# A change to a kernel

A Trainium2 kernel in Tile. Each change is traced through the code before it is run; then its result is given, and at the end why.

## The inputs

From the reference program:

~~~python
D_MODEL = 1024
BATCH = 1
SEQ = 1024
DEPTH = 1
CTX_LEN = 256
GRID_W = 64
RET_HEADS = 4
RET_DK = 128
RET_DV = 128
RET_QK = RET_HEADS * RET_DK
RET_V = RET_HEADS * RET_DV
DIFF_HEADS = 4
DIFF_HD = 64
DIFF_DV = 2 * DIFF_HD
DIFF_QK = DIFF_HEADS * 2 * DIFF_HD
DIFF_V = DIFF_HEADS * DIFF_DV
MIX_WIDTH = RET_V + DIFF_V
IN_COLS = 2 * RET_QK + 2 * RET_V + 2 * DIFF_QK + DIFF_V
D_FF = 2816
CONV_WIDTH = 3
CHUNK = 128
Q_BLOCK = 128
ROPE_BASE = 10000.0
EPS = 1e-6
GN_EPS = 1e-5
N_MOD = 6
kernel_name = "hybrid_retention_diffattn_dit_layer"
_drawn_inputs = setup_inputs
def setup_inputs(seed: int = 0) -> dict:
    key = jax.random.key(seed)
    ks = jax.random.split(key, 20)
    f32 = jnp.float32
    D = D_MODEL
    a = 5.0 + jnp.arange(RET_HEADS, dtype=f32)
    base_logit = jnp.log(2.0 ** a - 1.0)
    return {
        "x": jax.random.normal(ks[0], (BATCH, SEQ, D), f32),
        "c": jax.random.normal(ks[1], (BATCH, D), f32),
        "ctx": jax.random.normal(ks[2], (BATCH, CTX_LEN, D), f32),
        "c_ctx": jax.random.normal(ks[3], (D,), f32),
        "w_mod": jax.random.normal(ks[4], (DEPTH, D, N_MOD * D), f32) * (0.5 * D ** -0.5),
        "b_mod": jax.random.normal(ks[5], (DEPTH, N_MOD * D), f32) * 0.02,
        "norm1_g": 1.0 + 0.02 * jax.random.normal(ks[6], (DEPTH, D), f32),
        "w_in": jax.random.normal(ks[7], (DEPTH, D, IN_COLS), f32) * D ** -0.5,
        "ret_decay_logit": base_logit[None, None, :] + 0.1 * jax.random.normal(ks[8], (DEPTH, 2, RET_HEADS), f32),
        "ret_gn_g": 1.0 + 0.02 * jax.random.normal(ks[9], (DEPTH, 2, RET_V), f32),
        "diff_lambda": 0.1 * jax.random.normal(ks[10], (DEPTH, 4, DIFF_HD), f32),
        "diff_subln_g": 1.0 + 0.02 * jax.random.normal(ks[11], (DEPTH, DIFF_V), f32),
        "w_out": jax.random.normal(ks[12], (DEPTH, MIX_WIDTH, D), f32) * MIX_WIDTH ** -0.5,
        "norm2_g": 1.0 + 0.02 * jax.random.normal(ks[13], (DEPTH, D), f32),
        "w_up": jax.random.normal(ks[14], (DEPTH, D, 2 * D_FF), f32) * D ** -0.5,
        "conv_w": jax.random.normal(ks[15], (DEPTH, CONV_WIDTH, 2 * D_FF), f32) * CONV_WIDTH ** -0.5,
        "conv_b": 0.02 * jax.random.normal(ks[16], (DEPTH, 2 * D_FF), f32),
        "w_down": jax.random.normal(ks[17], (DEPTH, D_FF, D), f32) * D_FF ** -0.5,
        "final_g": 1.0 + 0.02 * jax.random.normal(ks[18], (D,), f32),
    }
def setup_inputs(seed=0):
    import zlib
    import numpy as np
    out = dict(_drawn_inputs(seed))
    spreads = {}
    factors = {'norm1_g': 6.214,
     'ret_gn_g': 8.0,
     'diff_lambda': 5.072,
     'diff_subln_g': 8.0,
     'norm2_g': 8.0,
     'conv_b': 8.0,
     'final_g': 2.903}
    for name, (base, spread) in spreads.items():
        noise = np.random.default_rng([zlib.crc32(name.encode()), seed]).standard_normal(out[name].shape)
        drawn = base * np.exp(spread * noise) if base else spread * noise
        out[name] = __import__('jax').numpy.asarray(drawn.astype(out[name].dtype))
    for name, factor in factors.items():
        out[name] = (out[name] * factor).astype(out[name].dtype)
    return out
~~~

## The kernel

This version passes the check below. Parts that the changes do not touch are left out, as marked.

~~~python
import itertools
from contextlib import ExitStack, nullcontext
import concourse.bass as bass
import concourse.tile as tile
from concourse import mybir
from concourse._compat import with_exitstack
F32 = mybir.dt.float32
F32R = mybir.dt.float32r
BF16 = mybir.dt.bfloat16
AF = mybir.ActivationFunctionType
ALU = mybir.AluOpType
AX = mybir.AxisListType
# ... lines 13 to 16 left out
KD = D // P
L = 1024
NT = L // P
# ... lines 20 to 23 left out
H = 4
# ... lines 25 to 51 left out
TAIL = 2
# ... lines 53 to 57 left out
OPS = dict(S="scores", M="least", E="exp", R="ratio", C="combine", T="turn", K="turned", V="values", O="out", Q="square", f="rstd", n="norm", Y="final", h="high", l="low")
TAU = dict(S0=0.6383, M0=1.1607, E0=1.3358, S1=0.0000, M1=0.2496, E1=0.5394, R=1.5264, C=1.9075, T0=2.7282, K0=2.9894, T1=2.0034, K1=2.3845, T2=2.5020, K2=2.8031, V0=3.2166, V1=3.3979, V2=3.4379, O=3.5960, Q=3.7453, f=4.1465, n=4.3243, Y=4.9985, h=5.1177, l=5.1770)
FORCE = (mybir.EngineType.PE, mybir.EngineType.DVE, mybir.EngineType.Activation, mybir.EngineType.SP)
# ... lines 61 to 79 left out
):
# ... lines 81 to 100 left out
    def in_order(start, engines=FORCE, end=None):
        last = {}
        for ins in nc.cur_bb.bb.instructions[start:end]:
            if ins.engine not in engines:
                continue
            if ins.engine in last:
                tc.add_manual_dep(ins, last[ins.engine].name, mybir.DependencyInfo(mybir.DependencyClass.NoSync, mybir.DependencyReason.DATA), reason="order")
            last[ins.engine] = ins
    def passes(ps, lt, rt, first, last, more=False):
        lh, ll = lt
        rh, rl = rt
        mm(ps, lh, rh, start=first, stop=False, skip_group_check=more)
# ... lines 113 to 134 left out
    with ExitStack() as p1:
# ... lines 136 to 143 left out
        ps_a = psl.enter_context(tc.tile_pool(name="psa1", bufs=2, space=PSUM))
        pst = psx.enter_context(tc.tile_pool(name="pst1", bufs=3, space=PSUM))
# ... lines 146 to 191 left out
        def load_rope(kind, eng=nc.sync):
            rtab = rp.tile([P, 2, L], F32, name="rtab")
            eng.dma_start(out=rtab, in_=rope[:, kind])
            return rtab
        def load_kvg(h, g, nm, r0, n, bufs=3):
# ... lines 197 to 203 left out
        def state_step(dst, prev, pu, h, d):
            if prev is None:
                marks["last"] = nc.vector.tensor_copy(dst, pu).ins
            else:
                marks["last"] = nc.vector.scalar_tensor_tensor(out=dst, in0=prev, scalar=cd[:, d * H + h : d * H + h + 1], in1=pu, op0=ALU.mult, op1=ALU.add).ins
# ... lines 209 to 215 left out
        class Step:
# ... lines 217 to 225 left out
            def first_state(self):
# ... lines 227 to 231 left out
                for c in range(NTC):
                    dst = rt.tile([P, P], F32, name="Sf")
                    state_step(dst, prev, pu[:, c, :], self.h, 0)
                    prev = dst
# ... lines 236 to 264 left out
            def turn(self):
                pt = pst.tile([P, P], F32, name="pyt", tag="tr")
                n = len(nc.cur_bb.bb.instructions)
                nc.tensor.transpose(pt, self.y, ident)
                marks["pyt"] = nc.cur_bb.bb.instructions[n:]
                c = self.t % 2 * P
                o = (self.t % 4 - 1) * P
                if self.t >= 4:
                    if c == 0:
                        steps["out"] = rt.tile([P, 2, 2 * P], F32, name="yrf", tag="yr")
                    nc.scalar.copy(steps["out"][:, 0, c : c + P], pt)
# ... lines 276 to 281 left out
                nc.scalar.copy(hi, pt)
                nc.vector.tensor_tensor(out=lo, in0=pt, in1=r32(hi), op=ALU.subtract)
# ... lines 284 to 297 left out
        def states_after(seq, waiting, ask):
            kv = ahead = prev = Sb = None
            for h, c in seq + [(None, None)]:
# ... lines 301 to 306 left out
                if cur is not None:
# ... lines 308 to 314 left out
                    dst = rt.tile([P, P], F32, name="S0", tag="Sf") if cc == 1 else Sb[:, NT - 1 if cc == 0 else cc - 3, :]
                    state_step(dst, prev, pu, hc, 1)
                    prev = dst
# ... lines 318 to 355 left out
        def weight_blocks():
            shared = rp.tile([P, 2, 2, 512], F32, name="g1", tag="rtab")
            g1 = shared[:, 0]
            blocks = {}
            def behind(ins):
                tc.add_manual_dep(ins, marks["pn"].name, mybir.DependencyInfo(mybir.DependencyClass.Sync, mybir.DependencyReason.DATA), reason="later")
# ... lines 362 to 369 left out
            def kept(dst, o):
                nc.gpsimd.dma_start(out=dst, in_=o)
# ... lines 372 to 377 left out
            for c in range(4):
# ... lines 379 to 382 left out
                    load(2, 0, True)
                    load(2, 1, True)
                    yield
                    load(3, 0, True)
                    yield
                wa, wb = blocks[c, 0], blocks.get((c, 1))
                for half in range(2):
                    yield
                    gated(wa, half)
                    if c % 2 and not half:
                        load(c, 1)
                        wb = blocks[c, 1]
                yield
                t1 = er.tile([P, 512], F32, name="t1", tag=("xa", "xb")[c % 2])
                with tc.issue_after(marks["last"]):
                    nc.vector.tensor_tensor(out=t1, in0=wa[:, 1, :], in1=wa[:, 0, :], op=ALU.subtract)
                kept(t1_d[c], t1)
                for half in range(2):
                    yield
                    gated(wb, half)
                kept(w2_d[c], wb)
                yield
                nc.vector.tensor_tensor(out=wa[:, 1, :], in0=wb[:, 1, :], in1=wa[:, 1, :], op=ALU.subtract)
                kept(w13_d[c], wa)
        def natural(wget, lhs, tiles, finish):
            for t in tiles:
                pt = mm_tile("pn")
                for k in range(KD):
                    passes(pt, lhs(t, k), wget(k, 0, 512), k == 0, k == KD - 1)
                    tick()
                finish(t, pt)
        def store_to(dst, func=AF.Copy, scale=1.0, c0=0, center=False):
            def fin(t, pt):
                st = ev.tile([P, 4, P], F32, name="st", bufs=3)
                marks["pn"] = nc.scalar.activation(st.rearrange("p h e -> p (h e)"), pt, func, scale=scale).ins
                if center:
                    mu = ev.tile([P, 32], F32, name="mu")[:, 0:4]
                    nc.vector.tensor_reduce(out=mu, in_=st, axis=AX.X, op=ALU.add)
                    nc.vector.tensor_scalar(out=mu, in0=mu, scalar1=1.0 / P, scalar2=None, op0=ALU.mult)
                    nc.vector.tensor_tensor(out=st, in0=st, in1=mu.unsqueeze(2).to_broadcast([P, 4, P]), op=ALU.subtract)
                nc.sync.dma_start(out=dst(c0 + t), in_=st)
            return fin
        def context_decayed(t, pt):
            for d, row in enumerate((ROW_KF[1], ROW_KB)):
                st = ev.tile([P, 4, P], F32, name="st", bufs=3)
                nc.vector.scalar_tensor_tensor(out=st, in0=pt.rearrange("p (h e) -> p h e", e=P), scalar=RET_SCALE, in1=kd[:, :, d].unsqueeze(2).to_broadcast([P, H, P]), op0=ALU.mult, op1=ALU.mult)
                nc.sync.dma_start(out=kvg_d[0][:, :, row, t, :], in_=st)
        def decayed(xa, h, hf):
            o = er.tile([P, 4, 2, P], F32, name="xq", tag="xhl")
            for d in range(2):
                nc.gpsimd.tensor_tensor(out=o[:, :, d], in0=xa.rearrange("p (t l) -> p t l", l=P), in1=qd[:, h, d].unsqueeze(1).to_broadcast([P, 4, P]), op=ALU.mult)
            nc.sync.dma_start(out=rqk_d[h][:, 4 * hf : 4 * hf + 4, 2:4], in_=o)
        def split_store(src, dst):
            n = src.shape[-1]
            hl = er.tile([P, 2, 512], F32R, name="xhl")
# ... lines 438 to 452 stand in the diff
            if blk == 32:
                split_store(xa, dst[h][:, :, :, c0 : c0 + 512])
            else:
                newest["sp"] = nc.sync.dma_start(out=dst[h][:, 4 * hf : 4 * hf + 4, :], in_=xa.rearrange("p (t l) -> p t l", l=P)).ins
            return xa
        def natural_copy(xa, h, hf):
            pk = pst.tile([P, 4, P], F32, name="pk", tag="tr")
            for i in range(4):
                nc.tensor.transpose(pk[:, i, :], xa[:, i * P : (i + 1) * P], ident)
            for d, row in enumerate((ROW_KF[0], ROW_KB)):
                st = ev.tile([P, 4, P], F32, name="st", bufs=3)
                nc.scalar.activation(st, pk, AF.Copy, scale=kd[:, h, d : d + 1])
                for i in range(2):
                    nc.sync.dma_start(out=kvg_d[1 + 2 * hf + i][:, h, row], in_=st[:, 2 * i : 2 * i + 2, :])
        def transposed(wget, dst, rtab, blk, scale, col0, order, nat=False, also=None):
            todo = []
            for h, hf in order:
                pt = mm_tile("pl")
                for k in range(KD):
                    passes(pt, wget(k, h * P, (h + 1) * P), tuple(hT[a][hf][:, k, :] for a in range(2)), k == 0, k == KD - 1)
# ... lines 473 to 479 stand in the diff
                    todo.append((xa, h, hf))
            for late_one in todo:
                natural_copy(*late_one)
        maccs, newest = {}, {}
        def after(engine):
            return tc.issue_after(newest[engine]) if engine in newest else nullcontext()
        def modulations():
            n_steps = 4 * KD
            wms = {}
            def step_load(n):
                wms[n] = m2p.tile([P, D], F32, name="wm2", bufs=3)
                with after("sp"):
                    nc.sync.dma_start(out=wms[n], in_=w_mod2[n // KD, n % KD])
            done = None
            for n in range(2):
                step_load(n)
            for n in range(n_steps):
                i, k = divmod(n, KD)
                if k == 0:
                    maccs[i] = m2p.tile([P, D], F32, name="macc", bufs=2)
                    nc.gpsimd.memset(maccs[i], 0.0)
                    nc.sync.dma_start(out=maccs[i][0:1, :], in_=rows[:, R_BMOD + (2 + i) * D : R_BMOD + (3 + i) * D])
                if n + 2 < n_steps:
                    step_load(n + 2)
                with after("dve"):
                    nc.vector.scalar_tensor_tensor(out=maccs[i], in0=wms.pop(n), scalar=csil[:, k, 0:1], in1=maccs[i], op0=ALU.mult, op1=ALU.add)
                for _ in range(MOD_TICKS):
                    if done is not None and k > 0:
                        next(done, None)
                    yield
                if k == KD - 1:
                    done = modulated2(i)
            for _ in range(MOD_TICKS):
                yield
            yield from done
        def modulated2(i):
            acc = maccs.pop(i)
            if i in (0, 3):
                dst = g1_d if i == 0 else g2_d
                for n in range(2):
                    pg = pst.tile([P, 512], F32, name="pg", tag="tr")
                    mm(pg, ones, acc[:, n * 512 : (n + 1) * 512], start=True, stop=True)
                    st = ev.tile([P, 512], F32, name="st", bufs=3)
                    nc.scalar.copy(st, pg)
                    nc.sync.dma_start(out=dst[:, n * 512 : (n + 1) * 512], in_=st)
                    yield
            else:
                pg = pst.tile([P, KD, 2], F32, name="pg2", tag="tr")
                for d in range(KD):
                    mm(pg[:, d, :], acc[:, d * P : (d + 1) * P], ones[:, 0:2], start=True, stop=True)
                    yield
                if i == 1:
                    nc.vector.tensor_copy(m2[:, 0, :], pg[:, :, 0])
                else:
                    nc.vector.tensor_scalar(out=m2[:, 1, :], in0=pg[:, :, 0], scalar1=1.0, scalar2=None, op0=ALU.add)
                    nc.vector.tensor_tensor(out=m2[:, 1, :], in0=m2[:, 1, :], in1=cl[:, COL_N2 : COL_N2 + KD], op=ALU.mult)
        by_head = [(h, hf) for h in range(H) for hf in range(2)]
        m2c = p1.enter_context(ExitStack())
        with ExitStack() as p0:
# ... lines 539 to 580 left out
            def modulate(tiles, d, who, hi, lo):
                n = len(tiles) * P
                pt = pst.tile([P, 512], F32, name="pt", tag="tr")
                for i, t in enumerate(tiles):
                    nc.tensor.transpose(pt[:, i * P : (i + 1) * P], t[:, d * P : (d + 1) * P], ident)
                sh = mcol[:, d, 0, who : who + 1]
                a = mcol[:, d, 1, who : who + 1]
                marks["high"] = nc.scalar.activation(hi, pt[:, :n], AF.Identity, scale=a, bias=sh).ins
                tmp = xp.tile([P, 512], F32, name="tmp", bufs=2)
                marks["full"] = nc.vector.tensor_scalar(out=tmp[:, :n], in0=pt[:, :n], scalar1=a, scalar2=sh, op0=ALU.mult, op1=ALU.add).ins
# ... lines 591 to 636 left out
            start = len(nc.cur_bb.bb.instructions)
# ... lines 638 to 733 left out
            in_order(start)
            assert next(halves2, None) is None
            turned_high, turned_full = marks["high"], marks["full"]
# ... lines 737 to 740 left out
        er = p1.enter_context(tc.tile_pool(name="er", bufs=2, reuse_waits="tile"))
        rp = p1.enter_context(tc.tile_pool(name="rp", bufs=1, reuse_waits="tile"))
# ... lines 743 to 752 left out
        rtab = load_rope(1)
# ... lines 754 to 756 left out
        transposed(wg, dk_d, rtab, 32, 1.0, LC, by_head[:3])
        for h in range(H):
            pt = mm_tile("pc")
            for k in range(KD):
                passes(pt[:, :LC], wg(k, h * P, (h + 1) * P), tuple(cT[a][:, k, :] for a in range(2)), k == 0, k == KD - 1)
                if k % 2:
                    tick()
            split_store(pt[:, :LC], dk_d[h][:, :, :, 0:LC])
        transposed(wg, dk_d, rtab, 32, 1.0, LC, by_head[3:])
        wg = stream_block(6)
        natural(wg, ctx_lhs, range(NTC), store_to(dv_row))
        with tc.tile_pool(name="rc0", bufs=1) as r0:
# ... lines 769 to 772 left out
            for dst, c0, n in ((dec, K_REL, H * 2 * P), (qd, K_Q, H * 2 * P), (mk, K_M, 2 * P)):
                nc.sync.dma_start(out=dst, in_=consts[:, c0 : c0 + n].rearrange("p (h d l) -> p h d l", d=2, l=P) if dst is not mk else consts[:, c0 : c0 + n].rearrange("p (d l) -> p d l", d=2))
# ... lines 775 to 802 left out
            nc.scalar.activation(cd, lg, AF.Exp, scale=float(P))
            for h in range(H):
                for d in range(2):
                    l1 = lg[:, d * H + h : d * H + h + 1]
                    nc.scalar.activation(dec[:, h, d, :], dec[:, h, d, :], AF.Exp, scale=l1)
                    nc.vector.tensor_tensor(out=dec[:, h, d, :], in0=dec[:, h, d, :], in1=mk[:, d, :], op=ALU.mult)
                    nc.scalar.activation(qd[:, h, d, :], qd[:, h, d, :], AF.Exp, scale=l1)
                    nc.scalar.activation(kd[:, h, d : d + 1], kd[:, h, d : d + 1], AF.Exp, scale=l1)
        wg = stream_block(1)
        rtab = load_rope(0)
        natural(wg, ctx_lhs, range(NTC), context_decayed)
        transposed(wg, [q[:, :, 1] for q in rqk_d], rtab, 64, RET_SCALE, 0, by_head, True)
        wg = stream_block(0)
        transposed(wg, [q[:, :, 0] for q in rqk_d], rtab, 64, 1.0, 0, by_head, also=decayed)
# ... lines 817 to 823 left out
        rt = rtx.enter_context(tc.tile_pool(name="rt", bufs=2, side="right", reuse_waits="tile"))
# ... lines 825 to 835 left out
        with tc.issue_after(marks["raw"]):
            rtab = load_rope(1)
        transposed(wg, dq_d, rtab, 32, -DIFF_SCALE, 0, by_head[: -TAIL - 2])
        mm_tiles[0] = itertools.cycle([ps_a])
        transposed(wg, dq_d, rtab, 32, -DIFF_SCALE, 0, by_head[-TAIL - 2 : -TAIL])
# ... lines 841 to 844 left out
        def loads(name, bufs=1, **kw):
            return aload.enter_context(tc.tile_pool(name=name, bufs=bufs, side="right", reuse_waits="tile", **kw))
        aq0, ak0, av, aq1, al = (loads(*args) for args in (("aq0",), ("ak0",), ("av", 2), ("aq1",), ("al", 2)))
# ... lines 848 to 853 left out
        class Unit:
            def __init__(self, i):
# ... lines 856 to 860 left out
                self.pa, self.p, self.pt, self.aT = {}, {}, {}, None
# ... lines 862 to 869 left out
            def exp(self, m):
                self.p[m] = al.tile([P, LK], F32, name=f"p{m}")
                self.exp_ins = nc.scalar.activation(self.p[m], self.pa[m][:, :LK], AF.Exp, scale=-1.0, bias=self.mt[:, m : m + 1], accum_out=self.s[:, m : m + 1]).ins
# ... lines 873 to 878 left out
            def turn(self, g):
                self.pt[g] = psa.tile([P, 4, P], F32, name="pt", tag="s", bufs=2)
                for i in range(min(4, NKT - 4 * g)):
                    nc.tensor.transpose(self.pt[g][:, i, :], self.p[0][:, (4 * g + i) * P : (4 * g + i + 1) * P], ident)
            def turned(self, g):
# ... lines 884 to 886 left out
                nc.scalar.copy(self.aT[:, 4 * g : 4 * g + n, :], self.pt[g][:, :n, :])
# ... lines 888 to 904 left out
            def norm(self):
                nc.scalar.activation(self.o, self.o, AF.Copy, scale=self.ss)
# ... lines 907 to 910 left out
            def high(self):
                nc.scalar.activation(self.y, self.py, AF.Copy, scale=self.gain)
            def low(self):
                if self.qt == 3:
                    opb[self.h] = op_tile("b", self.h)
                    nc.scalar.copy(opb[self.h][:, 0, :], yraw("y12", self.h))
                    later.append(dict(out=opb[self.h][:, 1, :], in0=yraw("y12", self.h), in1=r32(opb[self.h][:, 0, :]), op=ALU.subtract))
                if self.qt == 7:
                    s2, y22, y12 = (yraw(n, self.h) for n in ("s2", "y22", "y12"))
                    later.append(dict(out=s2, in0=y22, in1=yraw("s3", self.h), op=ALU.subtract))
                    later.append(dict(out=y12, in0=y12, in1=s2, op=ALU.subtract))
# ... lines 922 to 946 left out
                cur["v"] = av.tile([P, NKT, P], F32, name="va")
                nc.gpsimd.dma_start(out=cur["v"], in_=dv_d[:, h * P : (h + 1) * P].rearrange("(c p) e -> p c e", p=P))
            return dict(cur)
        warm = al.tile([P, 64], F32, name="warm", bufs=1)
        nc.scalar.activation(warm[:, 0:1], nlam, AF.Exp)
        fore = [load(i) for i in range(3)]
        for i in range(3):
            units[i] = Unit(i)
            vars(units[i]).update(fore[i])
        def begin(i, *todo):
            for op in todo:
                units[i].run(op)
                begun.add((i, op))
        class LastQueries:
            def __init__(self, h, hf):
                self.h, self.hf = h, hf
                self.pt = ps_a.tile([P, 512], F32, name="pl", tag="mm")
                self.xa = er.tile([P, 512], F32, name="xa")
                self.xb = er.tile([P, 512], F32, name="xb")
                self.cs, self.sn = (rtab[:, i, hf * 512 : (hf + 1) * 512] for i in range(2))
            def products(self, k0, k1):
                h = self.h
                for k in range(k0, k1):
                    passes(self.pt, wg(k, h * P, (h + 1) * P), tuple(hT[a][self.hf][:, k, :] for a in range(2)), k == 0, k == KD - 1)
            def swapped(self):
                for q in range(4):
                    nc.scalar.activation(self.xb[q * 32 : (q + 1) * 32, :], self.pt[(q ^ 1) * 32 : ((q ^ 1) + 1) * 32, :], AF.Copy, scale=-DIFF_SCALE)
            def cosine(self):
                nc.vector.scalar_tensor_tensor(out=self.xa, in0=self.pt, scalar=-DIFF_SCALE, in1=self.cs, op0=ALU.mult, op1=ALU.mult)
            def sine(self):
                nc.vector.tensor_tensor(out=self.xb, in0=self.xb, in1=self.sn, op=ALU.mult)
                nc.vector.tensor_tensor(out=self.xa, in0=self.xa, in1=self.xb, op=ALU.add)
            def high(self):
                self.hl = er.tile([P, 2, 512], F32R, name="xhl")
                nc.scalar.copy(self.hl[:, 0, :], self.xa)
            def low(self):
                nc.vector.tensor_tensor(out=self.hl[:, 1, :], in0=self.xa, in1=r32(self.hl[:, 0, :]), op=ALU.subtract)
            def store(self):
                c0 = self.hf * 512
                nc.sync.dma_start(out=dq_d[self.h][:, :, :, c0 : c0 + 512].rearrange("m p a l -> (m p) a l"), in_=r32(self.hl))
            def copied(self):
                nc.scalar.activation(self.xa, self.pt, AF.Copy, scale=-DIFF_SCALE)
            def swapped_by_dma(self):
                for q in range(4):
                    nc.sync.dma_start(out=self.xb[q * 32 : (q + 1) * 32, :], in_=self.xa[(q ^ 1) * 32 : ((q ^ 1) + 1) * 32, :])
            def rotated(self):
                self.hl = er.tile([P, 2, 512], F32R, name="xhl")
                hi, lo = (self.hl[:, i, :] for i in range(2))
                return [
                    nc.vector.tensor_tensor(out=self.xa, in0=self.xa, in1=self.cs, op=ALU.mult).ins,
                    nc.vector.tensor_tensor(out=self.xb, in0=self.xb, in1=self.sn, op=ALU.mult).ins,
                    nc.vector.tensor_tensor(out=self.xa, in0=self.xa, in1=self.xb, op=ALU.add).ins,
                    nc.scalar.copy(hi, self.xa).ins,
                    nc.vector.tensor_tensor(out=lo, in0=self.xa, in1=r32(hi), op=ALU.subtract).ins,
                ]
# ... lines 1002 to 1036 stand in the diff
    opp = ctx_y.enter_context(tc.tile_pool(name="opp", bufs=1, reuse_waits="tile"))
    wrS = ExitStack()
    wrp = wrS.enter_context(tc.tile_pool(name="wrp", bufs=7, reuse_waits="tile"))
    def op_tile(tag, k, name=None):
        return opp.tile([P, 2, 512], F32R, name=name or f"op{tag}{k}", tag=f"{tag}{k}")
    def op_tiles(tag, name):
        return [op_tile(tag, k, f"{name}{k}") for k in range(4)]
    PLACES = dict(s2=0, s3=2, y12=4, y22=6)
    raw_tiles = {}
    def yraw(n, k):
        key = n, k // 2
        if key not in raw_tiles:
            raw_tiles[key] = opp.tile([P, 2, 512], F32, name=f"{n}{k // 2}", tag=f"r{PLACES[n] + k // 2}")
        return raw_tiles[key][:, k % 2, :]
    opb, later = {}, []
    u_ops, v_ops, a_ops = {}, {}, {}
    def first_weights():
        srcs = [(u_ops, "u", c, w13_d[c][:, 0, :]) for c in range(4)] + [(v_ops, "v", c, w2_d[c][:, 0, :]) for c in range(4)]
        raws = []
        for i in range(len(srcs) + 3):
            k = i // 2
            if i < len(srcs):
                if i % 4 == 0:
                    yraw("s3", k)
                    nc.gpsimd.dma_start(out=raw_tiles["s3", k // 2], in_=yr_d[1][:, k : k + 2])
                if i % 2 == 0:
                    a_ops[k] = op_tile("a", k, "y11o")
                    nc.gpsimd.dma_start(out=a_ops[k], in_=yr_d[0][:, k])
                raws.append(wrp.tile([P, 512], F32, name="woraw"))
                nc.gpsimd.dma_start(out=raws[i], in_=srcs[i][3])
            if i >= 4 and i % 2 == 0:
                s3 = yraw("s3", k - 2)
                for a in range(2):
                    part = r32(a_ops[k - 2][:, a, :])
                    later.append(dict(out=s3, in0=(part, s3)[a], in1=(s3, part)[a], op=(ALU.subtract, ALU.add)[a]))
            if i >= 3:
                ops, tag, c, _ = srcs[i - 3]
                o = ops[c] = op_tile(tag, c)
                nc.scalar.copy(o[:, 0, :], raws[i - 3])
                later.append(dict(out=o[:, 1, :], in0=raws[i - 3], in1=r32(o[:, 0, :]), op=ALU.subtract))
            yield
    def next_op():
        if later:
            nc.gpsimd.tensor_tensor(**later.pop(0))
    prep = first_weights()
    with ExitStack() as p2:
        gap = p2.enter_context(tc.tile_pool(name="gap", bufs=1, reuse_waits="tile")).tile([P, GAP], F32, name="gap")
        at = p2.enter_context(tc.tile_pool(name="at", bufs=2, reuse_waits="tile"))
        psa = p2.enter_context(tc.tile_pool(name="psa", bufs=1, space=PSUM, reuse_waits="tile"))
        start = len(nc.cur_bb.bb.instructions)
        order = sorted(TAU.items(), key=lambda it: it[1] % 1.0)
        emitted = {}
        for n in range(n_units + 8):
            if 2 < n < n_units:
                units[n] = Unit(n)
                vars(units[n]).update(fore[n])
            for op, t in order:
                u = n - int(t)
                if 0 <= u < n_units and (u, op) not in begun:
                    emitted[u, op] = len(nc.cur_bb.bb.instructions)
                    units[u].run(op)
                if op == "f" and 8 <= n < n_units + 4:
                    next(prep, None)
                    with tc.issue_after(units[u].pool_ins.ins):
                        for _ in range(1 + (n > 18)):
                            next_op()
            if n == 5:
                first_aT.close()
                ak.append(loads("ak1"))
            if n + 3 < n_units:
                with tc.issue_after(units[n - 5].pool_ins.ins) if n >= 5 else nullcontext():
                    fore.append(load(n + 3))
        in_order(start)
        def between(first, ins, then):
            first, then = (nc.cur_bb.bb.instructions[emitted[k]] for k in (first, then))
# ... lines 1112 to 1118 stand in the diff
    while later:
        next_op()
    aload.close()
    wrS.close()
    ctx_r = ctx.enter_context(ExitStack())
    wst = ctx_r.enter_context(tc.tile_pool(name="wst", bufs=2, side="right"))
    wop = ctx_r.enter_context(tc.tile_pool(name="wop", bufs=6, side="right"))
    def split_op(src):
        hi = wop.tile([P, 4, P], F32R, name="whi")
        lo = wop.tile([P, 4, P], F32R, name="wlo")
        nc.scalar.copy(hi, src)
        nc.vector.tensor_tensor(out=lo, in0=src, in1=r32(hi), op=ALU.subtract)
        return hi, lo
    def raw_load(name, src, pool=None):
        o = (pool or wst).tile([P, KD, P], F32, name=name)
        nc.sync.dma_start(out=o, in_=src)
        return o
    def product(ps, op, tt, first):
        hi, lo = op
        for k in range(4):
            passes(ps, (hi[:, k, :], lo[:, k, :]), (tt[k][:, 0, :], tt[k][:, 1, :]), first and k == 0, k == 3, not first)
            tick()
    rawp = ExitStack()
    x1hp = rawp.enter_context(tc.tile_pool(name="x1h", bufs=1, side="right"))
    rwp = rawp.enter_context(tc.tile_pool(name="rwp", bufs=1, side="right"))
    x1lS = ExitStack()
    x1lp = x1lS.enter_context(tc.tile_pool(name="x1l", bufs=1, side="right"))
    xo = x1lS.enter_context(tc.tile_pool(name="xo", bufs=1, side="right"))
    x1 = [(x1lp if t < 4 else x1hp).tile([P, D], F32, name=f"x1_{t}") for t in range(NT)]
    raw0 = rwp.tile([P, KD, 512], F32, name="raw0")
    sm2 = rwp.tile([P, 64], F32, name="sm2")
    def x1_load(ts):
        for t in ts:
            nc.sync.dma_start(out=x1[t], in_=x[t * P : (t + 1) * P, :])
    C = 512
    left, right = slice(0, C), slice(C, D)
    def squared(t, c):
        nc.sync.dma_start(out=x1_d[t][:, c], in_=x1[t][:, c])
        sq = xo.tile([P, 512], BF16, name="sq2", bufs=2)
        first = c == (left if t < 4 else right)
        col = sm2[:, t : t + 1] if first else sm2[:, NT + t : NT + t + 1]
        nc.scalar.activation(sq, x1[t][:, c], AF.Square, scale=float(D) ** -0.5, accum_out=col)
        if first:
            nc.vector.tensor_scalar(out=col, in0=col, scalar1=EPS, scalar2=None, op0=ALU.add)
    def norm2(t):
        squared(t, right if t < 4 else left)
        rs = sm2[:, t : t + 1]
        nc.vector.tensor_tensor(out=rs, in0=rs, in1=sm2[:, NT + t : NT + t + 1], op=ALU.add)
        nc.gpsimd.tensor_tensor(out=rs, in0=rs, in1=mhalf[:, :1], op=ALU.pow)
        src = x1[t]
        if t >= 4:
            x1[t] = opp.tile([P, D], F32, name=f"xs{t}", tag=f"w{t - 4}")
        return nc.vector.tensor_scalar(out=x1[t], in0=src, scalar1=rs, scalar2=None, op0=ALU.mult).ins
    def turned(hf, d, raw, on_act):
        pt = turn_tile[0]()
        for i in range(4):
            nc.tensor.transpose(pt[:, i * P : (i + 1) * P], x1[4 * hf + i][:, d * P : (d + 1) * P], ident)
        if on_act:
            nc.scalar.activation(raw, pt, AF.Identity, scale=m2[:, 1, d : d + 1], bias=m2[:, 0, d : d + 1])
        else:
            nc.vector.tensor_scalar(out=raw, in0=pt, scalar1=m2[:, 1, d : d + 1], scalar2=m2[:, 0, d : d + 1], op0=ALU.mult, op1=ALU.add)
# ... lines 1180 to 1197 left out
    with ExitStack() as p3:
        psr = p3.enter_context(tc.tile_pool(name="psr", bufs=1, space=PSUM, side="right", reuse_waits="tile"))
        pso = p3.enter_context(tc.tile_pool(name="pso", bufs=1, space=PSUM, reuse_waits="tile"))
        def others(name):
            return [(psr if r < 2 else pso).tile([P, C], F32, name=f"{name}{r}", tag=f"o{r}") for r in range(4)]
        def out_product(ps, r, y, w, first):
            rs = slice(r * P, (r + 1) * P)
            for k in range(4):
                passes(ps, (y[k][:, 0, rs], y[k][:, 1, rs]), (w[k][:, 0, :], w[k][:, 1, :]), first and k == 0, k == 3, not first)
# ... lines 1207 to 1212 left out
        def c_ops(n):
            o = [wst.tile([P, 2, C], F32R, name=n, tag=("wra", "wrb")[k % 2]) for k in range(4)]
# ... lines 1215 to 1217 left out
        def raw_sums(n, tag):
            o = [wop.tile([P, C], F32, name=n, tag=tag) for _ in range(4)]
# ... lines 1220 to 1227 left out
        for r in range(2):
            psr.tile([P, C], F32, name="spare", tag=f"o{r}")
        w22raw, t1raw = raw_sums("w22", "whi"), raw_sums("t1", "wlo")
        x1_load(range(4))
        t2raw = [wop.tile([P, C], F32, name="t2", tag=("whi", "wlo")[k % 2]) for k in range(4)]
        for k in range(4):
            nc.vector.tensor_tensor(out=t2raw[k], in0=w22raw[k], in1=t1raw[k], op=ALU.subtract)
        chain = [psr.tile([P, C], F32, name=f"oc{r}", tag=f"c{r}") for r in (3, 0, 1, 2)]
# ... lines 1236 to 1286 left out
        for r in (3, 0, 1, 2):
            out_product(chain[r], r, y22o, t4o, False)
            added = to_x1(4 + r, left, chain[r])
            if r != 3:
                tc.add_manual_dep(scaled, added.name, mybir.DependencyInfo(mybir.DependencyClass.NoSync, mybir.DependencyReason.DATA), reason="order")
# ... lines 1292 to 1295 left out
        ordered = len(nc.cur_bb.bb.instructions)
# ... lines 1297 to 1304 left out
    pst = pstS.enter_context(tc.tile_pool(name="pst3", bufs=2, space=PSUM, side="right", reuse_waits="tile"))
# ... lines 1306 to 1349 left out
        return (next(bank_cycle) if pool is None else pool).tile([P, 512], F32, name=name, tag="bank")
# ... lines 1351 to 1369 left out
    chain, second, first, fifth, third = {}, {}, {}, {}, {}
    ops = [combined(j) for j in range(NSUM)]
    for ins in nc.cur_bb.bb.instructions[ordered:]:
        if ins.engine == mybir.EngineType.Pool:
            tc.add_manual_dep(ins, last_scaled.name, mybir.DependencyInfo(mybir.DependencyClass.Sync, mybir.DependencyReason.DATA), reason="later")
    split_ahead = []
    beside(turned1(), 0.5, -2.5)
    for j in range(NPRE):
# ... lines 1378 to 1381 left out
        if j < 2:
            split_ahead += [split_op(ops[i][("p5", "p3")[j]]) for i in range(NSUM)]
            first[j] = first_sum(chain[j], second[j])
# ... lines 1385 to 1398 left out
    with ExitStack() as p4:
# ... lines 1400 to 1402 left out
        def conv_middle(u, idx):
            t = up.tile([P, L], F32, name="tconv", bufs=4)
            nc.scalar.activation(t, u, AF.Identity, scale=conv_tap(1, idx), bias=cl[:, COL_CB + idx : COL_CB + idx + 1])
# ... lines 1406 to 1412 left out
        held = {}
# ... lines 1414 to 1430 left out
        class Block:
            def __init__(self, j):
# ... lines 1433 to 1437 left out
                if j in first:
                    self.ua, self.third, self.fifth = first[j], third[j], fifth[j]
# ... lines 1440 to 1446 left out
            def begin(self):
                j = self.j
                if j >= NPRE:
                    self.chain, second[j] = bank("chain"), bank("second")
                    product(self.chain, self.op("p1"), B11, True)
                    product(second[j], self.op("p2"), B21, True)
                if j not in first:
                    self.ua = first_sum(self.chain, second[j])
                self.ub = up.tile([P, L], F32, name="ub")
# ... lines 1456 to 1469 left out
            def seventh_out(self):
                copied = nc.scalar.copy(self.ub[:, 512:], self.chain).ins
                return copied, nc.vector.tensor_tensor(out=self.ub[:, 512:], in0=self.fifth, in1=self.ub[:, 512:], op=ALU.add).ins
# ... lines 1473 to 1476 left out
            def middle(self, other):
                self.sixth()
                copied = self.sixth_out()
                if self.j == 3:
                    with tc.issue_after(copied):
# ... lines 1482 to 1484 left out
                with tc.issue_after(copied) if self.j < 6 else nullcontext():
# ... lines 1486 to 1493 left out
                copied, added = self.seventh_out()
                if late:
                    with tc.issue_after(copied):
# ... lines 1497 to 1499 left out
            def end(self):
# ... lines 1501 to 1521 left out
        start = len(nc.cur_bb.bb.instructions)
        b0, b1 = Block(0), Block(1)
        b0.begin()
        b1.begin()
# ... lines 1526 to 1567 left out
        in_order(start, FORCE[:3])
        last, blk = b2, b3
        for j in range(3, NF):
            if j + 1 < NF:
                raws.append(up_load(j + 1))
            if j > 3:
                blk = Block(j)
            blk.begin()
            last.end()
            if j > 3:
                last.left()
            blk.middle(last)
            last = blk
        last.end()
# ... lines 1582 to 1586 left out
        def step(pd, a, b, first, last, more=False, ts=range(4)):
            for t in ts:
                passes(pd[t], tuple(g[:, t * P : (t + 1) * P] for g in a), b, first, last, more)
        c1 = [bank(f"c1_{t}", psB if t < 2 else psC) for t in range(4)]
        c2 = [bank(f"c2_{t}", psA) for t in range(4)]
        for m in range(2):
            pa = flat(raw_load("wra", a_d[0][m].rearrange("p c (a b) -> p (c a) b", b=P)))
            pb = wst.tile([P, KD, P], F32, name="wrb")
            for r in range(2):
                nc.sync.dma_start(out=pb[:, 4 * r : 4 * r + 4, :], in_=w_down[2 * m + r][:, :C].rearrange("p (a b) -> p a b", b=P))
            pb = flat(pb)
            for i, cc in enumerate((c1, c2)):
                step(cc, split1(pa[:, i * C : (i + 1) * C]), split1(pb[:, i * C : (i + 1) * C]), m == 0, False)
# ... lines 1600 to 1606 left out
    with ExitStack() as p5:
# ... lines 1608 to 1610 left out
        slots = itertools.cycle(("wra", "wrb"))
        def a_pair(i, m, n=2, alone=False):
# ... lines 1613 to 1615 left out
            raw = flat(raw)[:, : n * C]
            if alone:
                return [split1(raw[:, c * C : (c + 1) * C]) for c in range(n)]
            o = dop.tile([P, 2, 2 * C], F32R, name="ghl")
            nc.scalar.copy(o[:, 0, : n * C], raw)
            nc.vector.tensor_tensor(out=o[:, 1, : n * C], in0=raw, in1=r32(o[:, 0, : n * C]), op=ALU.subtract)
            return [tuple(o[:, a, c * C : (c + 1) * C] for a in range(2)) for c in range(n)]
        def less(o, a, b):
            nc.vector.tensor_tensor(out=o, in0=a, in1=b, op=ALU.subtract)
        def resident(dtype):
            return wres.tile([P, C], dtype, name="W", bufs=4 * M)
# ... lines 1627 to 1629 left out
        for m in range(2, M + 2):
            m %= M
            for r, c in ((0, 0), (1, 0), (0, 1), (1, 1)):
                W[m, r, c] = resident(F32)
                nc.sync.dma_start(out=W[m, r, c], in_=w_down[2 * m + r][:, c * C : (c + 1) * C])
# ... lines 1635 to 1649 left out
        halves = [slice(0, C), slice(C, D)]
# ... lines 1651 to 1653 left out
        def add_to(pd, r, c):
            for t in range(4):
                dst = acc[4 * r + t][:, halves[c]]
                nc.vector.tensor_tensor(out=dst, in0=pd[t], in1=dst, op=ALU.add)
        def x1_half(t, c):
            xt = fin.tile([P, C], F32, name="x1t", bufs=4)
            nc.sync.dma_start(out=xt, in_=x1_d[t][:, halves[c]])
            return xt
        def gated(t, c, src=None, xt=None):
            if xt is None:
                xt = x1_half(t, c)
            dst = acc[t][:, halves[c]]
            nc.vector.tensor_tensor(out=dst, in0=dst if src is None else src, in1=g2bc[:, halves[c]], op=ALU.mult)
            nc.vector.tensor_tensor(out=dst, in0=dst, in1=xt, op=ALU.add)
        def squared(t, c):
            jk = fin.tile([P, C], BF16, name="jk", bufs=2)
# ... lines 1670 to 1712 left out
        start = len(nc.cur_bb.bb.instructions)
        def times_gate(src):
            o = fin.tile([P, C], F32, name="gtd", bufs=4)
            nc.vector.tensor_tensor(out=o, in0=src, in1=g2bc[:, C:], op=ALU.mult)
            return o
        def right_half(t, o):
            dst = acc[t][:, C:]
            nc.vector.tensor_tensor(out=dst, in0=o, in1=dst, op=ALU.add)
            squared(t, 1)
        def gained(r):
            dst = acc[r][:, C:]
            nc.vector.tensor_tensor(out=dst, in0=dst, in1=fg[:, C:], op=ALU.mult)
        products = [times_gate(pd) for pd in c1]
        def rows_first(m):
            if m == 0:
                for t in range(4):
                    right_half(4 + t, products[t])
# ... lines 1730 to 1743 left out
        def finished(r):
            nc.scalar.activation(acc[r][:, C:], acc[r][:, C:], AF.Copy, scale=sm4[:, r, 0:1])
            (nc.scalar if r == 7 else nc.sync).dma_start(out=out[r * P : (r + 1) * P, C:], in_=acc[r][:, C:])
            scaled(r, 0, C)
# ... lines 1748 to 1756 left out
        in_order(start)
def shape_constants():
# ... lines 1759 to 1771 left out
    for kind, hd in ((0, 128), (1, 64)):
# ... lines 1773 to 1775 left out
        cs, sn = np.cos(ang).astype(f).T, np.sin(ang).astype(f).T
        reps = P // hd
        rope[:, kind, 0] = np.concatenate([cs, cs] * reps, axis=0)
        rope[:, kind, 1] = np.concatenate([-sn, sn] * reps, axis=0)
# ... lines 1780 to 1822 left out
~~~

## The check

Each version is built for the chip and then run in the instruction-level simulator with its race detector on. The run must end, and the outputs must be finite and agree with the reference within bounds. A version can fail by a data race, a semaphore race, a deadlock, NaN or inf, wrong values, a read of memory that it has not written, or a refusal by the build. The simulator fills memory that was never written with NaN and refuses most reads of bytes that still belong to an earlier tile. Tile gives a tile its slot at its first write; tiles of one tag take their slots in the order in which the code first writes them, while other ready work may be reordered; a deadlock over slots is found when the kernel is built.

## Change 1, to the kernel above

~~~diff
--- before.py
+++ after.py
@@ -438,15 +438,20 @@
             nc.scalar.copy(hl[:, 0, :n], src)
             nc.vector.tensor_tensor(out=hl[:, 1, :n], in0=src, in1=r32(hl[:, 0, :n]), op=ALU.subtract)
             newest["sp"] = nc.sync.dma_start(out=dst.rearrange("m p a l -> (m p) a l"), in_=r32(hl[:, :, :n])).ins
-        def rotated(pt, dst, rtab, blk, scale, col0, h, hf):
+        def rotated(pt, dst, rtab, blk, scale, col0, h, hf, cosine_first=False):
             xa = er.tile([P, 512], F32, name="xa")
             xb = er.tile([P, 512], F32, name="xb")
+            cs = rtab[:, 0, hf * 512 : (hf + 1) * 512]
+            sn = rtab[:, 1, hf * 512 : (hf + 1) * 512]
+            def cosine():
+                nc.vector.scalar_tensor_tensor(out=xa, in0=pt, scalar=scale, in1=cs, op0=ALU.mult, op1=ALU.mult)
+            if cosine_first:
+                cosine()
             for q in range(P // blk):
                 o = (q ^ 1) * blk
                 nc.scalar.activation(xb[q * blk : (q + 1) * blk, :], pt[o : o + blk, :], AF.Copy, scale=scale)
-            cs = rtab[:, 0, hf * 512 : (hf + 1) * 512]
-            sn = rtab[:, 1, hf * 512 : (hf + 1) * 512]
-            nc.vector.scalar_tensor_tensor(out=xa, in0=pt, scalar=scale, in1=cs, op0=ALU.mult, op1=ALU.mult)
+            if not cosine_first:
+                cosine()
             nc.vector.tensor_tensor(out=xb, in0=xb, in1=sn, op=ALU.mult)
             newest["dve"] = nc.vector.tensor_tensor(out=xa, in0=xa, in1=xb, op=ALU.add).ins
             c0 = col0 + hf * 512
@@ -473,7 +478,7 @@
                     tick()
                     if len(todo) == 2 and k == 1:
                         natural_copy(*todo.pop(0))
-                xa = rotated(pt, dst, rtab, blk, scale, col0, h, hf)
+                xa = rotated(pt, dst, rtab, blk, scale, col0, h, hf, (h, hf) == by_head[-TAIL - 1] and blk == 32 and not col0)
                 if also:
                     also(xa, h, hf)
                 if nat:
@@ -1002,35 +1007,38 @@
         begun = set()
         start = len(nc.cur_bb.bb.instructions)
         qa, qb = [LastQueries(*by_head[i]) for i in (-2, -1)]
-        begin(0, "S1", "M1", "E1")
+        begin(0, "S1", "M1")
         qa.products(0, 2)
         for ins in marks["pyt"]:
             tc.add_manual_dep(ins, nc.cur_bb.bb.instructions[-1].name, mybir.DependencyInfo(mybir.DependencyClass.NoSync, mybir.DependencyReason.DATA), reason="order")
-        qa.products(2, 4)
-        begin(0, "S0", "M0")
-        qa.products(4, KD)
+        qa.products(2, 3)
+        begin(0, "E1", "S0", "M0")
+        qa.products(3, 4)
+        begin(1, "S1")
         begin(0, "E0")
-        qa.cosine()
-        qa.swapped()
+        begin(1, "M1", "E1")
         begin(0, "R", "C")
+        qa.products(4, 6)
+        begin(1, "S0", "M0")
+        qa.products(6, KD)
+        qa.copied()
+        begin(1, "E0")
+        qa.swapped_by_dma()
+        begin(2, "S1")
         qb.products(0, 2)
-        begin(1, "S1", "M1")
-        qa.sine()
-        begin(1, "E1")
-        qa.high()
+        begin(2, "M1")
+        begin(1, "R", "C")
+        begin(2, "E1", "S0")
         qb.products(2, 4)
-        begin(1, "S0", "M0")
-        qa.low()
+        begin(2, "M0")
+        rotation = qa.rotated()
         qa.store()
-        begin(1, "E0")
-        qb.products(4, 6)
-        begin(2, "S1", "M1")
-        qb.products(6, KD)
+        qb.products(4, KD)
         qb.copied()
-        begin(2, "E1", "S0")
-        in_order(start, FORCE[:3])
         qb.swapped_by_dma()
+        end = len(nc.cur_bb.bb.instructions)
         rotation = qb.rotated()
+        in_order(start, FORCE[:3], end)
         qb.store()
         psl.close()
     ctx_y = ctx.enter_context(ExitStack())
@@ -1112,7 +1120,9 @@
             assert first.engine == ins[0].engine == then.engine
             for one, two in zip([first, *ins], [*ins, then]):
                 tc.add_manual_dep(two, one.name, mybir.DependencyInfo(mybir.DependencyClass.NoSync, mybir.DependencyReason.DATA), reason="order")
-        between((2, "M0"), rotation[:2], (3, "M1"))
+        between((3, "M1"), rotation[1:2], (2, "R"))
+        first = nc.cur_bb.bb.instructions[emitted[3, "M1"]]
+        tc.add_manual_dep(first, rotation[0].name, mybir.DependencyInfo(mybir.DependencyClass.NoSync, mybir.DependencyReason.DATA), reason="order")
         between((3, "C"), rotation[2:3], (1, "f"))
         between((2, "K0"), rotation[3:4], (1, "n"))
         between((5, "M1"), rotation[4:], (4, "R"))
~~~

### Trace

1. The diff, hunk by hunk.
 - `rotated` gains `cosine_first`. It touches `xa`, `xb`, the PSUM tile `pt` and `rtab`.
 - `transposed` sets that flag for one block.
 - The opening sequence is reordered. Units 0 to 2 (`S/M/E/R/C`) interleave with `qa` and `qb`; `qa` uses `copied`, `swapped_by_dma` and `rotated`; `in_order` gets an `end` before `qb.rotated()`.
 - The manual edges change. `rotation[0]` goes before (3,"M1"), and `rotation[1]` goes between (3,"M1") and (2,"R").

2. When does `cosine_first` fire? `TAIL = 2` and `by_head` has 8 entries, so `by_head[-3]` is (2,1). With `blk == 32` and `col0 == 0`, only the `dq_d` call matches. The `dk_d` calls have `col0 = LC`, and the `rqk_d` calls have `blk` 64. `cs` and `sn` are now bound before use in both branches. The DVE product and the ACT copies both only read `pt`, and they write different tiles. The Trainium skill's PSUM page says two engines reading one bank still collide; the kernel relies on Tile, which serializes same-bank pairs in either order. `xa` and `xb` have separate tags, so swapping their first writes leaves the order within each tag intact.

3. `qa` values. `copied` writes `xa = scale * pt`. `swapped_by_dma` writes `xb[q*32:(q+1)*32]` from `xa[(q^1)*32:...]` for q = 0..3, which covers all 128 partitions. Then `xa *= cs`, `xb *= sn`, `xa += xb`, `hi` and `lo`. The old path had `pt * scale * cs` plus the swapped product; the terms are the same up to rounding. The in-place `xa *= cs` overwrites what the four DMAs read, and Tile records that hazard from the tile accesses. `hl` is created in `rotated()`, and `qa.store()` comes after it. `low` and `high` are not called again. The list returned for `qa` is overwritten by the `qb` list, which is the one the edges use.

4. Operand legality. The swaps are SBUF to SBUF with matching shape and dtype on SP. The DVE two-input ops start at partition 0 on both sides. `copied` reads PSUM on ACT and writes fp32 SBUF. Nothing here is illegal.

5. Slots in `er` (bufs 2). The `xa` order is (2,0), (2,1), `qa`, `qb`. `qa.xa` is first written by `copied`, after `split_store` of (2,0) is emitted. `qb.xa` follows (2,1). For `xhl`, `qa.hl` follows the store of (2,0) and `qb.hl` that of (2,1). `ps_a` has two buffers; `qb.products(0, 2)` needs the tile of (2,1), whose readers are all emitted earlier. These waits point backwards in emission order.

6. Score tiles. Could the interleave ask for a slot before its release? The printed lines omit the pool of the early scores. With 1280 keys a tile is 3 banks, so two slots is the tight assumption. S1(0) takes a and S0(0) takes b. S1(1) needs E1(0), emitted before S0(0). S0(1) needs E0(0), emitted after S1(1) and before S0(1). S1(2) needs E1(1), already emitted. S0(2) needs E0(1), emitted before `begin(2, "S1")`. All six close. In the loop, S1(3) needs E1(2), which is begun, and S0(3) at 3.6383 needs E0(2) at 3.3358.

7. `p` tiles (`al`, bufs 2). E1(2) reuses the slot of p1(0), whose last use is C(0), emitted before `qa.products(4, 6)`. E0(1) takes the second p0 slot. E0(2) runs at 2 + 1.3358 = 3.3358, after T0(0) at 2.7282. R(1) and C(1) are emitted after E1(1) and E0(1), so no unwritten sum is read.

8. Does the loop repeat or skip an op? `begun` holds S1, M1, E1, S0, M0, E0, R and C for units 0 and 1, and S1, M1, E1, S0 and M0 for unit 2. The loop skips exactly those. The first remaining ops are T1(0) at 2.0034, then K1(0), T2(0), and at n = 3 E0(2), R(2) and C(2). Nothing is lost.

9. Do the keys of `emitted` exist? (2,"M0") is now begun and would give a KeyError, but the diff no longer asks for it. (3,"M1"), (2,"R"), (3,"C"), (1,"f"), (2,"K0"), (1,"n"), (5,"M1") and (4,"R") are all emitted in the loop. The pair M1 and R with a DVE op already stands in `between((5, "M1"), rotation[4:], (4, "R"))`, so the engine assert holds.

10. Cycles from the edges. M1(3) is at 3.2496 and R(2) at 3.5264, so `rotation[1]` fits forward. C(3) at 4.9075 then `rotation[2]` then f(1) at 5.1465. K0(2) at 4.9894 then `rotation[3]` then n(1) at 5.3243. `rotation[4]` sits between 5.2496 and 5.5264. `rotation[0]` needs `qb.copied` and the swap DMAs, all emitted earlier. Because `end` is taken before `qb.rotated()`, the first chain does not bind these five.

11. Could space freed from `er` or `rp` make a loop tile wait on `rotation[1]`? K1(0) at 2.3845 waiting on it would close a ring: M1(3) needs S1(3), which sits behind T0(0) on PE, and T0(0) reuses the slot that K1(0) frees (`tag="s", bufs=2`). That needs an early `aT` lying over `rtab` or `qb.xb`. The placement of `first_aT` and the size `GAP` are left out. `first_aT.close()` at n == 5 shows a separate pool for the early units, until K1(3) at 5.3845, which is after both `rotation[1]` and `rotation[4]`. No overlap is visible.

12. The `marks["pyt"]` edge is the one backward edge. It still names the last matmul of `qa.products(0, 2)`, preceded in the chain only by S1(0) on PE. E1(0) moving later takes a dependency away from before it. Later copies of `pyt` do not feed those matmuls.

13. Stores and PSUM reuse. `qa.store` and `qb.store` write `dq_d` blocks of head 3, read by much later loads that Tile tracks. `psl.close()` follows `qb.store`; `qb.pt` has its single reader, `copied`, inside the chain.

14. Weighing. No certain fault was found. The riskiest new access is `rotation[1]`, now behind M1(3), reading `xb` and `rtab` while loop tiles fill freed space; the separate early pool ended by `first_aT.close()` at n == 5 is the line that closes it as far as shown. The residual risk is a slot deadlock in unseen placement. The forecast is that the version passes.

Verdict before the run: it passes the check (chance of passing: 82 in 100).

### Result

The version passed the check.

## Why change 1 passed

A near version deadlocked:

~~~text
DeadlockException: Deadlock detected!
Tile p0_4769 (needed by I-4770, InstActivation from kernel.py::877) is waiting for a slot of tag 'p0' (without tag= or offset=, a tile's tag is its name) of pool 'al' (bufs=2); all of that tag's slots are held by p0_4699, p0_4729.
If the tiles on a line above must be live at the same time, raise bufs= for their tag or give some of them another tag.
  line 1829, in kernel: with tile.TileContext(nc) as tc:
~~~

From that version to this one:

~~~diff
--- before.py
+++ after.py
@@ -1031,5 +1031,5 @@
         begin(2, "E1", "S0")
         qb.products(2, 4)
-        begin(2, "M0", "E0")
+        begin(2, "M0")
         rotation = qa.rotated()
         qa.store()
~~~

The weakest place is the `p0` tag of `al`, which has two slots. `exp(0)` allocates `p0` and first writes it, and `turn` reads `self.p[0]`. Units 0 and 1 take both slots in the prologue, so unit 2's `E0` needs unit 0's tile released. Its printed last readers are T1(0), T2(0) and T0(0), at 2.0034, 2.5020 and 2.7282, all emitted in the loop at n = 2.

`begin(2, "M0")` leaves E0(2) to the loop at n = 3 (3.3358), behind those reads.

The near version had `begin(2, "M0", "E0")` before `qb.copied()`. The message shows an activation waiting for a third `p0` while two earlier ones hold the tag, which fits E0(2) in the prologue. `in_order(start, FORCE[:3], end)` then puts `qb.copied` behind E0(2) on ACT.

The message does not name the rest of the ring. Likely the turns' `psa` tiles need PSUM that `psl.close()` gives back only after `qb.copied` has read `qb.pt`.

The deciding rule comes from the message: a new tile of a tag cannot be first written while all `bufs` slots are held. In-order issue comes from the code's `in_order` edges. Tile found this at build, so no program existed.

On a chip. No chip run of this version is shown, and a pass in the simulator leaves that open.

The trace in hindsight. Step 7 decided it: E0(2) "runs at 2 + 1.3358 = 3.3358, after T0(0) at 2.7282".

Step 12 is false in "the one backward edge": `between` also makes `rotation[1]` to `rotation[4]` wait on loop instructions emitted later, such as (3,"M1"). Its "takes a dependency away from before it" is false too: E1(0) is an ACT instruction, `in_order` chains each engine by itself, and `qa.products(0, 2)` never waited on it.

Step 11 is false in "until K1(3) at 5.3845, which is after both". `first_aT.close()` runs after the n = 5 operations, K1(3) among them. The window of `rotation[4]` also reaches 5.5264, later than 5.3845.

Step 6 assumed the score slots, and steps 11 and 14 rested on left-out placement. The pass settles that no slot deadlock arises from that placement.

To carry over. When an operation that first writes a pooled tile is moved into a hand-ordered prologue, count the tag's slots and check that the last readers of the tile it replaces do not depend on anything queued behind it on its engine.
